# A change to a kernel

A Trainium2 kernel in Tile for eight cores. Each change is traced through the code before it is run; then its result is given, and at the end why.

## The inputs

From the reference program:

~~~python
D_MODEL = 1024
BATCH = 1
SEQ = 256
DEPTH = 2
GRID_W = 64
CTX_LEN = 256
ROPE_THETA = 10000.0
NORM_EPS = 1e-6
LB_FLOOR = 1e-30
Q_BLOCK = 128
CHUNK = 64
DA_HEADS = 4
DA_QK_DIM = 64
DA_V_DIM = 2 * DA_QK_DIM
HG_HEADS = 4
HG_K_DIM = 64
HG_V_DIM = 64
GD_HEADS = 4
GD_K_DIM = 64
GD_V_DIM = 64
GD_CONV = 3
FFN_CONV = 3
D_FF = 2816
DA_QK_W = DA_HEADS * 2 * DA_QK_DIM
DA_V_W = DA_HEADS * DA_V_DIM
HG_K_W = HG_HEADS * HG_K_DIM
HG_V_W = HG_HEADS * HG_V_DIM
GD_K_W = GD_HEADS * GD_K_DIM
GD_V_W = GD_HEADS * GD_V_DIM
MIX_W = DA_V_W + HG_V_W + GD_V_W
IN_SPLIT = (DA_QK_W, DA_QK_W, DA_V_W, HG_K_W, HG_V_W, 2 * HG_K_W, HG_V_W,
            2 * GD_K_W + GD_V_W, 2 * GD_HEADS, 2 * GD_HEADS, GD_V_W)
IN_COLS = sum(IN_SPLIT)
F32 = jnp.float32
kernel_name = "hybrid_diffattn_hgrn2_gdn_convffn_dit"
_drawn_inputs = setup_float32
def setup_float32(seed: int = 0) -> dict:
    key = jax.random.key(0)
    ks = jax.random.split(key, 24)
    def nrm(k, shape, s):
        return jax.random.normal(k, shape, F32) * s
    dt = jnp.exp(jax.random.uniform(ks[15], (DEPTH, 2, GD_HEADS), F32, math.log(1e-3), math.log(1e-1)))
    return {
        'x': nrm(ks[0], (BATCH, SEQ, D_MODEL), 1.0),
        'c': nrm(ks[1], (BATCH, D_MODEL), 1.0),
        'ctx': nrm(ks[2], (BATCH, CTX_LEN, D_MODEL), 1.0),
        'c_ctx': nrm(ks[3], (D_MODEL,), 1.0),
        'ada_w': nrm(ks[4], (DEPTH, D_MODEL, 6 * D_MODEL), 0.5 * D_MODEL ** -0.5),
        'ada_b': nrm(ks[5], (DEPTH, 6 * D_MODEL), 0.01),
        'norm_g': 1.0 + nrm(ks[6], (DEPTH, 4, D_MODEL), 0.02),
        'w_in': nrm(ks[7], (DEPTH, D_MODEL, IN_COLS), D_MODEL ** -0.5),
        'w_out': nrm(ks[8], (DEPTH, MIX_W, D_MODEL), MIX_W ** -0.5),
        'da_lambda': nrm(ks[9], (DEPTH, 4, DA_QK_DIM), 0.1),
        'da_subln_g': 1.0 + nrm(ks[10], (DEPTH, DA_V_DIM), 0.02),
        'hg_lb_logits': nrm(ks[11], (DEPTH, 2, HG_K_W), 0.1),
        'hg_norm_g': 1.0 + nrm(ks[12], (DEPTH, HG_V_DIM), 0.02),
        'gd_conv_w': nrm(ks[13], (DEPTH, GD_CONV, 2 * GD_K_W + GD_V_W), GD_CONV ** -0.5),
        'gd_a_log': jnp.log(jax.random.uniform(ks[14], (DEPTH, 2, GD_HEADS), F32, 1.0, 16.0)),
        'gd_dt_bias': dt + jnp.log(-jnp.expm1(-dt)),
        'gd_norm_g': 1.0 + nrm(ks[16], (DEPTH, GD_V_DIM), 0.02),
        'ffn_w_up': nrm(ks[17], (DEPTH, D_MODEL, 2 * D_FF), D_MODEL ** -0.5),
        'ffn_conv_w': nrm(ks[18], (DEPTH, FFN_CONV, 2 * D_FF), FFN_CONV ** -0.5),
        'ffn_conv_b': nrm(ks[19], (DEPTH, 2 * D_FF), 0.01),
        'ffn_w_down': nrm(ks[20], (DEPTH, D_FF, D_MODEL), D_FF ** -0.5),
    }
def setup_float32(seed=0):
    import zlib
    import numpy as np
    out = dict(_drawn_inputs(seed))
    spreads = {}
    factors = {'norm_g': 2.873,
     'da_lambda': 4.228,
     'da_subln_g': 8.0,
     'hg_lb_logits': 8.0,
     'hg_norm_g': 8.0,
     'gd_norm_g': 8.0,
     'ffn_conv_b': 8.0}
    for name, (base, spread) in spreads.items():
        noise = np.random.default_rng([zlib.crc32(name.encode()), seed]).standard_normal(out[name].shape)
        drawn = base * np.exp(spread * noise) if base else spread * noise
        out[name] = jnp.asarray(drawn.astype(out[name].dtype))
    for name, factor in factors.items():
        out[name] = (out[name] * factor).astype(out[name].dtype)
    return out
def setup_inputs():
    return {k: jnp.asarray(v).astype(jnp.bfloat16) for k, v in setup_float32(0).items()}
~~~

## The kernel

This version passes the check below. Parts that the changes do not touch are left out, as marked.

~~~python
# ... lines 1 to 4 stand in the diff
from concourse import mybir
BF = mybir.dt.bfloat16
F32 = mybir.dt.float32
U8 = mybir.dt.uint8
AF = mybir.ActivationFunctionType
OP = mybir.AluOpType
AX = mybir.AxisListType
G8 = [list(range(8))]
EPS = 1e-6
LEV = [1, 2, 4, 8, 16, 32, 64]
FT = [(0, 128), (128, 128), (256, 96)]
def input_shard_spec():
    ax = ("core_a", "core_b", "hbm")
    return {
        "ada_w": (None, None, ax),
        "ada_b": (None, ax),
        "ffn_w_down": (None, ax, None),
    }
def _tables():
# ... lines 24 to 28 left out
    PL = np.zeros((2, 128, 2, 256), np.float32)
# ... lines 30 to 44 left out
    rows, cols = tok // 64, tok % 64
# ... lines 46 to 62 left out
    t["mu"] = np.ascontiguousarray(mx.transpose(2, 1, 0))
    s = np.arange(128)
    t["incl"] = (s[:, None] <= s[None, :]).astype(np.float32).astype(bf)
    sel = np.zeros((128, 4, 64), np.float32)
    for R in range(8):
        for i in range(16):
            for c in range(4):
                sel[R * 16 + i, c, c * 16 + i] = 1
    t["sel"] = sel.astype(bf)
# ... lines 72 to 87 stand in the diff
    nc = tc.nc
    V, A, PE, PO, SP = nc.vector, nc.scalar, nc.tensor, nc.gpsimd, nc.sync
    pid = nc.partition_id()
    d = pid % 2
    h = pid // 2
    tabs = {k: nc.inline_tensor(v, name="tab_" + k) for k, v in _tables().items()}
    with (
        tc.sbuf_pool(name="cst", bufs=1) as cp,
        tc.sbuf_pool(name="wts", bufs=1) as wp,
        tc.sbuf_pool(name="act", bufs=1) as ap,
        tc.sbuf_pool(name="tmp", bufs=2) as tp,
        tc.psum_pool(name="psp", bufs=1) as pp,
        tc.manual_schedule(engines={mybir.EngineType.SP, mybir.EngineType.Pool}),
    ):
# ... lines 102 to 112 left out
        def ps(st=None):
            st = stream(st)
            return pp.tile([128, 512], F32, name=nm("ps"), tag="ps" + st, bufs=NB[st])
        def psb(st=None):
            st = stream(st)
            return pp.tile([128, 1024], BF, name=nm("psb"), tag="ps" + st, bufs=NB[st])
        def T(shape, dt=BF, name="t", pool=None, tag=None):
            return (pool or ap).tile(shape, dt, name=nm(name), tag=tag or name)
        def mm(out, lhsT, rhs, start=True, stop=True):
            return PE.matmul(out, lhsT, rhs, start=start, stop=stop)
        cond = cp.tile([16, 128], BF, name="cond")
        SP.dma_start(out=cond[0:8, :], in_=ins["c"][0].rearrange("(k p) -> k p", p=128))
        SP.dma_start(out=cond[8:16, :], in_=ins["c_ctx"][:].rearrange("(k p) -> k p", p=128))
        xo = ap.tile([64, 1024], BF, name="xo_in", tag="send")
        for src, r0 in ((ins["x"], 0), (ins["ctx"], 32)):
            for c in range(2):
                A.dma_start(
# ... lines 130 to 138 stand in the diff
            for hf in range(2):
                SP.dma_start(
                    out=w[:, hf * 4:hf * 4 + 4, :],
                    in_=ins["ada_w"][l].rearrange("(k p) n -> p k n", p=128)[:, hf * 4:hf * 4 + 4, :])
            adaw.append(w)
        load_ada(0)
        adab = cp.tile([12, 128], BF, name="adab")
        SP.dma_start(out=adab[:], in_=ins["ada_b"][:, :].rearrange("l (j p) -> (l j) p", p=128))
        ngr = cp.tile([64, 128], BF, name="ngr")
        SP.dma_start(out=ngr[:], in_=ins["norm_g"][:, :, :].rearrange("l m (k p) -> (l m k) p", p=128))
# ... lines 149 to 151 left out
        def load_in(l):
            wi = ins["w_in"][l].rearrange("(k p) n -> p k n", p=128)
            wa = wp.tile([128, 8, 128], BF, name=f"wa{l}", tag="wa")
            wr = wp.tile([128, 8, 128], BF, name=f"wr{l}", tag="wr")
            wg = wp.tile([128, 8, 192], BF, name=f"wg{l}", tag="wg")
            wb = wp.tile([128, 8, 322], BF, name=f"wb{l}", tag="wb")
            wab = wp.tile([128, 8, 16], BF, name=f"wab{l}", tag="wab")
# ... lines 159 to 167 stand in the diff
            wi = ins["w_in"][l].rearrange("(k p) n -> p k n", p=128)
            for j in range(2):
                SP.dma_start(out=W[l]["wa"][:, :, j * 64:j * 64 + 64], in_=wi[:, :, bass.ds(pid * 64 + 512 * j, 64)])
        def load_gate(l):
            wi = ins["w_in"][l].rearrange("(k p) n -> p k n", p=128)
            wgate = wp.tile([128, 8, 512], BF, name=f"wgate{l}", tag="wgate")
            SP.dma_start(out=wgate[:, :, 0:256], in_=wi[:, :, 2560:2816])
            SP.dma_start(out=wgate[:, :, 256:512], in_=wi[:, :, 3600:3856])
            W[l].update(wgate=wgate)
        def load_wo(l, dep=None):
# ... lines 178 to 180 left out
            for q in range(2):
                SP.dma_start(out=wo[:, q * 4:q * 4 + 4, :], in_=ins["w_out"][l].rearrange("(k p) n -> p k n", p=128)[:, q * 4:q * 4 + 4, :])
            W[l].update(wo=wo)
        def load_ffn(l, dep=None):
# ... lines 185 to 189 left out
            up = ins["ffn_w_up"][l].rearrange("(k p) n -> p k n", p=128)
            for j in range(2):
                SP.dma_start(out=wu[:, :, j * 352:j * 352 + 352], in_=up[:, :, bass.ds(pid * 352 + 2816 * j, 352)])
            for i, (o, n) in enumerate(FT):
                SP.dma_start(out=wd[0:n, i, :], in_=ins["ffn_w_down"][l, o:o + n, :])
# ... lines 195 to 209 stand in the diff
        lpb = cp.tile([128, 2, 256], BF, name="lpb")
        lbl = cp.tile([128, 2, 64], BF, name="lbl")
        gdab = cp.tile([128, 2, 2], BF, name="gdab")
        hgn = cp.tile([64, 2, 64], BF, name="hgn")
        gdn = cp.tile([64, 2, 64], BF, name="gdn")
        dan = cp.tile([64, 2, 128], BF, name="dan")
        D = SP.dma_start
        D(out=gcr[:], in_=ins["gd_conv_w"].rearrange("l j (q x) -> (l j) q x", q=3)[:, :, bass.ds(h * 64, 64)])
        load_in(0)
        def load_more(dep):
            gated(W[0]["wa"][0:1, 0, 0:1], dep)
            gated(tf[0:1, 0:1], dep)
            load_qk(0)
# ... lines 223 to 229 stand in the diff
            D(out=fcr[0:6], in_=ins["ffn_conv_w"].rearrange("l j (g x) -> (l j) g x", g=2)[:, :, bass.ds(pid * 352, 352)])
            D(out=fcr[6:8], in_=ins["ffn_conv_b"].rearrange("l (g x) -> l g x", g=2)[:, :, bass.ds(pid * 352, 352)])
# ... lines 232 to 238 stand in the diff
            load_ffn(0)
            load_in(1)
            load_qk(1)
# ... lines 242 to 249 stand in the diff
            p = ps()
# ... lines 251 to 260 stand in the diff
        PE.transpose(p0[:, 32:96], ngr[:], ident[0:64, 0:64])
        condT = cp.tile([128, 2, 8], BF, name="condT")
        V.tensor_copy(condT[:].rearrange("p w k -> p (w k)"), p0[:, 0:16])
        adabT = cp.tile([128, 12], F32, name="adabT")
        V.tensor_copy(adabT[:], p0[:, 16:28])
        ngT = cp.tile([128, 2, 4, 8], F32, name="ngT")
# ... lines 267 to 269 left out
        def conditioning(l):
            pt = ps()
            for j in range(6):
                for k in range(8):
                    mm(pt[:, j * 2:j * 2 + 2], adaw[l][:, k, j * 128:j * 128 + 128], condT[:, :, k], start=(k == 0), stop=(k == 7))
            mymod = cp.tile([128, 6, 2], F32, name=f"mymod{l}")
            V.tensor_tensor(mymod[:], pt[:, 0:12].rearrange("p (j w) -> p j w", w=2),
                            adabT[:, l * 6:l * 6 + 6].unsqueeze(2).to_broadcast([128, 6, 2]), OP.add)
            ev = cp.tile([128, 8, 12], F32, name=f"modT{l}")
# ... lines 279 to 283 left out
            for st in range(2):
                gs = cp.tile([128, 8, 2], F32, name=f"gs{l}{st}")
                V.tensor_scalar(gs[:], mod(l, 3 * st + 1), 1.0, None, OP.add)
                V.tensor_tensor(gs[:], gs[:], ngT[:, l, 2 * st, :].unsqueeze(2).to_broadcast([128, 8, 2]), OP.mult)
# ... lines 288 to 290 left out
        def gate_rows(l, st):
            g = T([128, 8, 2], F32, "gtmp", tp)
            V.tensor_tensor(g[:], mod(l, 3 * st + 2), ngT[:, l, 2 * st + 1, :].unsqueeze(2).to_broadcast([128, 8, 2]), OP.mult)
            gb = T([128, 8, 64], BF, "gbtmp", tp)
            V.tensor_copy(gb[:].rearrange("p k (w t) -> p k w t", w=2), g[:].unsqueeze(3).to_broadcast([128, 8, 2, 32]))
            pt = psb("D")
            for k in range(8):
                PE.transpose(pt[0:64, k * 128:k * 128 + 128], gb[:, k, :], ident[:])
            r = cp.tile([64, 1024], BF, name=f"gate{l}{st}")
            V.tensor_copy(r[:], pt[0:64, :])
# ... lines 301 to 313 stand in the diff
            for k in range(8):
                PE.transpose(pt[:, k * n:k * n + n], xn[0:n, k * 128:k * 128 + 128], ident[0:n, 0:n])
            return pt
        def mod_gather(l, st, n, name, pt):
            ho = T([128, 8, 64], BF, name + "o", tp)
            nw = n // 32
            tmp = T([128, 512], F32, "modtmp", tag="lab")
            gv = GS[l, st][:, :, 0:nw].unsqueeze(3).to_broadcast([128, 8, nw, 32])
            sv = mod(l, 3 * st)[:, :, 0:nw].unsqueeze(3).to_broadcast([128, 8, nw, 32])
            tv = tmp[:, 0:8 * n].rearrange("p (k w t) -> p k w t", k=8, w=nw)
            V.tensor_tensor(tv, pt[:, 0:8 * n].rearrange("p (k w t) -> p k w t", k=8, w=nw), gv, OP.mult)
            hov = ho[:].rearrange("p k t -> p (k t)")[:, 0:8 * n]
            V.tensor_tensor(hov.rearrange("p (k w t) -> p k w t", k=8, w=nw), tv, sv, OP.add)
# ... lines 327 to 340 left out
        def conv3(pv, w, n, ncol, out, bias=None):
            if bias is None:
                A.activation(out, pv, AF.Copy, scale=w(1))
            else:
                A.activation(out, pv, AF.Identity, scale=w(1), bias=bias)
            s = ncol // 256
            o3 = out.rearrange("p (s t) -> p s t", s=s)
# ... lines 348 to 366 stand in the diff
            p1 = psb("D")
            fcw = cp.tile([128, 3, 2, 8], F32, name="fcw")
            V.memset(fcw[:], 0.0)
            for i, (o, n) in enumerate(FT):
                for g in range(2):
                    PE.transpose(p1[0:n, (i * 2 + g) * 8:(i * 2 + g) * 8 + 8], fcr[:, g, o:o + n], ident[0:8, 0:8])
                V.tensor_copy(fcw[0:n, i].rearrange("p g r -> p (g r)"), p1[0:n, i * 16:i * 16 + 16])
            coef = []
            for l in range(2):
# ... lines 376 to 380 left out
                V.tensor_reduce(sm[:], pr[:], AX.X, OP.add)
                A.activation(sm[:], sm[:], AF.Exp)
                lam = T([128, 1], F32, "lam", tp)
                V.tensor_tensor(lam[:], sm[:, 0:1], sm[:, 1:2], OP.subtract)
# ... lines 385 to 397 left out
            lb1 = cp.tile([128, 64], F32, name="lb1")
            V.tensor_tensor(lb1[:], e01[:, 1, :], sme[:], OP.mult)
            lb1m = cp.tile([128, 64], F32, name="lb1m")
            V.tensor_scalar(lb1m[:], lb1[:], -1.0, 1.0, OP.mult, OP.add)
            lb1f = cp.tile([128, 64], F32, name="lb1f")
            V.tensor_scalar(lb1f[:], lb1[:], 1e-30, None, OP.max)
            return fcw, coef, lb1m, lb1f
        for l in range(2):
            w = W[l]
            lam_init = 0.8 - 0.6 * math.exp(-0.3 * l)
            hown, hTt = (hown0, hTt0) if l == 0 else mod_gather(l, 0, 64, "hT", norm_part(64))
            hP = hTt[:].rearrange("p w k r t -> p k w (r t)")
            hN = hTt[:].rearrange("p w k r (c i) -> p k w c r i", c=2)
            if l == 1:
                load_ffn(1, hTt[0:1, 0, 0, 0, 0:1])
            for j in range(4):
                PO.tensor_copy(w["wr"][:, :, j * 32:j * 32 + 32], w["wa"][:, :, (j ^ 1) * 32:(j ^ 1) * 32 + 32])
            PO.tensor_copy(w["wb"][:, :, 320:322].unsqueeze(3), w["wab"][:].rearrange("p k (a x) -> p k a x", a=2)[:, :, :, bass.ds(d * 4 + h, 1)])
# ... lines 416 to 453 stand in the diff
                mm(pR[:, 0:256], w["wr"][:, k, :], hP[:, k, 0], start=(k == 0), stop=(k == 7))
            qT = T([64, 512], BF, "qT")
            kT = T([64, 512], BF, "kT")
            t1 = T([128, 256], F32, "t1")
            t2 = T([128, 256], F32, "t2")
            V.tensor_tensor(t1[:], pA[:, 0:256], rope[:, 0, :], OP.mult)
            V.tensor_tensor(t2[:], pR[:, 0:256], rope[:, 1, :], OP.mult)
            qn_ = lambda b: qT[:, b * 256:b * 256 + 256].rearrange("p (c r i) -> p r c i", r=8, c=2)
            pv_ = lambda a: a.rearrange("p (r c i) -> p r c i", r=8, c=2)
            V.tensor_tensor(qn_(0), pv_(t1[0:64]), pv_(t2[0:64]), OP.add)
            V.tensor_tensor(kT[:, 0:256], t1[64:128], t2[64:128], OP.add)
            A.activation(qn_(1), pv_(pA[0:64, 256:512]), AF.Copy, scale=0.125)
            A.activation(kT[:, 256:512], pA[64:128, 256:512], AF.Copy)
            pg = ps("D")
            nown = 64 if l == 0 else 32
# ... lines 469 to 534 stand in the diff
                A.activation(egr[b * 64:b * 64 + 64, :], pgr[b * 64:b * 64 + 64, b * 256:b * 256 + 256], AF.Exp)
            gq, gk, gkb = (T([128, 256], BF, n) for n in ("gq", "gk", "gkb"))
            for i, dst in enumerate((gq, gk, gkb)):
                p = ps("A")
                for b in range(2):
                    for j in range(2):
                        mm(p[b * 64:b * 64 + 64, 0:256], xf[:, b * 2 + j, i * 64:i * 64 + 64], pm[:, j, :], start=(j == 0), stop=(j == 1))
                (A.copy if i == 1 else V.tensor_copy)(dst[:], p[:, 0:256])
            xt = T([128, 4, 256], BF, "xt")
            for b in range(2):
                p = ps("A")
                for c in range(2):
                    for j in range(2):
                        mm(p[:, c * 256:c * 256 + 256], pm[:, j, c * 128:c * 128 + 128], xf[:, b * 2 + j, 64:320], start=(j == 0), stop=(j == 1))
                (A.copy if b == 1 else V.tensor_copy)(xt[:, b * 2:b * 2 + 2, :].rearrange("p c e -> p (c e)"), p[:])
# ... lines 550 to 553 left out
                p = ps("A")
# ... lines 555 to 568 left out
                p = ps("A")
# ... lines 570 to 576 left out
                p = ps("A")
# ... lines 578 to 582 left out
                    py = ps("A")
# ... lines 584 to 589 left out
                    pz = ps("A")
# ... lines 591 to 612 left out
                p = ps("A")
# ... lines 614 to 618 left out
                p = ps("A")
# ... lines 620 to 624 left out
            p = ps("A")
# ... lines 626 to 629 left out
            p = ps("A")
# ... lines 631 to 634 left out
            p = ps("A")
# ... lines 636 to 644 left out
            p = ps("A")
# ... lines 646 to 649 left out
            V.tensor_tensor(qw[0:64], qg[0:64], p[0:64, 0:256], OP.subtract)
            if l == 0:
                V.tensor_tensor(qw[64:128, 128:256], qg[64:128, 128:256], p[64:128, 128:256], OP.subtract)
# ... lines 653 to 655 left out
            for b in blks:
                p = ps("A")
                for c in (2 * b, 2 * b + 1):
                    o_ = p[:, (c % 2) * 64:(c % 2) * 64 + 64]
                    mm(o_, SCT[:, c, :], uw[:, c, 0:64], start=True, stop=(c == 2))
# ... lines 661 to 690 stand in the diff
                v = lambda t: t.rearrange("p (n u x) -> p n u x", u=2, x=B)
                bv, ev = v(hb[:]), v(E[:, li, :])
                ref = bv[:, :, 0, B - 1:B]
                nb = 128 // B
                V.tensor_tensor(ev[:, :, 0, :], ref.to_broadcast([128, nb, B]), bv[:, :, 0, :], OP.subtract)
                V.tensor_tensor(ev[:, :, 1, :], bv[:, :, 1, :], ref.to_broadcast([128, nb, B]), OP.subtract)
            hb2 = r3(hb[:])
            V.tensor_tensor(r3(E[:, 7, :]), hb2[:, :, 127:128].to_broadcast([128, 2, 128]), hb2, OP.subtract)
            PO.tensor_copy(E[:, 8, :], hb[:])
            Eb = T([128, 9, 256], BF, "Eb")
            A.activation(Eb[:], E[:], AF.Exp)
            el = T([128, 2], F32, "el")
            A.activation(el[:], hb2[:, :, 127], AF.Exp)
            QE = T([128, 8, 256], BF, "QE")
            KE = T([128, 8, 256], BF, "KE")
            bl = lambda a, n: a[:].unsqueeze(1).to_broadcast([128, n, 256])
            V.tensor_tensor(KE[:], Eb[:, 0:8, :], bl(hk, 8), OP.mult)
# ... lines 708 to 747 left out
            for b in blks:
                p = ps("H")
                for c in (2 * b, 2 * b + 1):
                    o_ = p[:, (c % 2) * 64:(c % 2) * 64 + 64]
# ... lines 752 to 761 left out
            for qt in range(nch):
                lo = 0 if qt < 2 else 256
                nk = 512 - lo
                pS = ps("D")
# ... lines 766 to 771 left out
                ptp = psb("D")
# ... lines 773 to 776 left out
                pO = ps("D")
                for c in range(nk // 128):
                    mm(pO[:, 0:128], PT[:, c * 128:c * 128 + 128], vda[:, lo // 128 + c, :], start=(c == 0), stop=(c == nk // 128 - 1))
                V.reciprocal(sm[:], sm[:])
                V.tensor_tensor(sm[:], sm[:], coef[l][:], OP.mult)
                A.activation(send[:, qt, 0:128], pO[:, 0:128], AF.Copy, scale=sm[:])
            rx = T([64, 8, 256], BF, "rx", tag="Eb")
            with tc.collective(replica_groups=G8, shared_outs=[rx[:]], sems=1) as cc:
                (recv,) = cc.sems
                inc = cc.remote_dma_broadcast_einops(rx[0:nown], send[:, 0:nch, :], remote_sem=recv, rearrange="R (S i) c f -> S (c i) R f")
                cc.wait_inc(recv, inc, acquire=[rx[:]])
            sd = T([64, 4, 256], F32, "sd", tag="QE")
            rv = rx[0:nown].rearrange("p (h d) f -> p h d f", d=2)
            V.tensor_tensor(sd[0:nown], rv[:, :, 0, :], rv[:, :, 1, :], OP.add)
            sqo = T([64, 4, 256], F32, "sqo", tag="KE")
            A.activation(sqo[0:nown], sd[0:nown], AF.Square)
# ... lines 793 to 803 stand in the diff
            V.scalar_tensor_tensor(mixn[0:nown, 0:512].rearrange("p (h e) -> p h e", h=4), da_o[0:nown], 1.0 - lam_init,
                                   dan[0:nown, l, :].unsqueeze(1).to_broadcast([nown, 4, 128]), OP.mult, OP.mult)
            for i in range(2):
                th = T([64, 4, 64], F32, "th", tp)
                V.tensor_tensor(th[0:nown], sd[0:nown, :, 128 + 64 * i:192 + 64 * i], ro[0:nown, :, 2 + i:3 + i].to_broadcast([nown, 4, 64]), OP.mult)
                V.tensor_tensor(mixn[0:nown, 512 + 256 * i:768 + 256 * i].rearrange("p (h e) -> p h e", h=4), th[0:nown], gate[0:nown, i], OP.mult)
            pt = psb()
            for k in range(8):
                PE.transpose(pt[:, k * nown:k * nown + nown], mixn[0:nown, k * 128:k * 128 + 128], ident[0:nown, 0:nown])
            mT = T([128, 512], BF, "mT")
            V.tensor_copy(mT[:, 0:8 * nown], pt[:, 0:8 * nown])
            def add_normed(pm2, st):
                s2_ = T([64, 2], F32, "s2_", tp)
                junk = T([64, 1024], BF, "junk", tag="KE")
                for hf in range(2):
# ... lines 819 to 827 stand in the diff
                    V.scalar_tensor_tensor(tmp[0:nown, hs], pm2[hf][0:nown, :], rr[0:nown], GB[l, st][0:nown, hs], OP.mult, OP.mult)
                    V.tensor_tensor(xr[0:nown, hs], xr[0:nown, hs], tmp[0:nown, hs], OP.add)
            pmx = [ps(), ps()]
            for hf in range(2):
# ... lines 832 to 837 stand in the diff
                load_wo(1, fTt[0:1, 0, 0:1])
            fT = fTt[:].rearrange("p r (k c i) -> p k c r i", k=8, c=nch)
            acts = []
            for i, (o, n) in enumerate(FT):
                us = []
                for gv in range(2):
                    p = ps()
                    for k in range(8):
                        mm(nat(p, n, nt), w["wu"][:, k, gv * 352 + o:gv * 352 + o + n], fT[:, k], start=(k == 0), stop=(k == 7))
                    u = T([128, 512], F32, "fu", tag=(("cv", "cv2"), ("qk", "sq"))[gv][i % 2])
# ... lines 848 to 854 stand in the diff
            ff = T([128, 4, 1024], BF, "ff", tag="bigA")
            for c in range(nch):
                for hf in range(2):
                    p = ps()
                    for i, (o, n) in enumerate(FT):
                        mm(p[:], acts[i][0:n, c * 128:c * 128 + 128], w["wd"][0:n, i, hf * 512:hf * 512 + 512], start=(i == 0), stop=(i == 2))
                    (A.copy if hf else V.tensor_copy)(ff[:, c, hf * 512:hf * 512 + 512], p[:])
# ... lines 862 to 864 left out
                inc = cc.remote_dma_broadcast_einops(rf[:, 0:nch, :], ff[:, 0:nch, :], remote_sem=recv, rearrange="R (S i) c f -> S (R i) c f")
                cc.wait_inc(recv, inc, acquire=[rf[:]])
            pf = [ps(), ps()]
# ... lines 868 to 874 stand in the diff
            xa = T([32, 8, 512], BF, "xa", tag=("bigA", "bigB")[hf])
            with tc.collective(replica_groups=G8, shared_outs=[xa[:]], sems=1) as cc:
                (recv,) = cc.sems
                inc = cc.remote_dma_broadcast_einops(xa[:], xb[:, hf * 512:hf * 512 + 512], remote_sem=recv, repeat="R p c -> S p R c")
                cc.wait_inc(recv, inc, acquire=[xa[:]])
            for c in range(2):
                (SP if c else A).dma_start(
                    out=outs[0][0, c * 128:c * 128 + 128, hf * 512:hf * 512 + 512].rearrange("(r i) f -> i r f", i=16),
                    in_=xa[c * 16:c * 16 + 16, :, :])
~~~

## The check

Each version is built for the chip and then run in the instruction-level simulator with its race detector on. The run must end, and the outputs must be finite and agree with the reference within bounds. A version can fail by a data race, a semaphore race, a deadlock, NaN or inf, wrong values, a read of memory that it has not written, or a refusal by the build. The simulator fills memory that was never written with NaN and refuses most reads of bytes that still belong to an earlier tile. Tile gives a tile its slot at its first write; tiles of one tag take their slots in the order in which the code first writes them, while other ready work may be reordered; a deadlock over slots is found when the kernel is built.

## Change 1, to the kernel above

~~~diff
--- before.py
+++ after.py
@@ -1,4 +1,5 @@
 import math
+from contextlib import ExitStack
 import numpy as np
 import ml_dtypes
 import concourse.bass as bass
@@ -72,16 +73,17 @@
     ds = np.zeros((2, 128, 2), np.float32)
     ds[0, :, 0] = 1
     ds[1, :, 1] = -1
-    tb = np.zeros((2, 128, 1536), np.float32)
+    tb = np.zeros((2, 128, 2048), np.float32)
     tb[:, :, 0:512] = PM.reshape(2, 128, 512)
     tb[:, :, 512:1024] = PN.reshape(2, 128, 512)
-    tb[:, :, 1024:1152] = t["ident"].astype(np.float32)
-    tb[:, :, 1152:1280] = t["incl"].astype(np.float32)
-    tb[:, :, 1280:1536] = sel.reshape(128, 256)
-    tf = np.zeros((2, 128, 1026), np.float32)
-    tf[:, :, 0:512] = PL.reshape(2, 128, 512)
-    tf[:, :, 512:1024] = t["rope"].reshape(128, 512)
-    tf[:, :, 1024:1026] = ds
+    tb[:, :, 1024:1536] = PL.reshape(2, 128, 512)
+    tb[:, :, 1536:1664] = t["ident"].astype(np.float32)
+    s = np.arange(128)
+    tb[:, :, 1664:1792] = np.where(s[:, None] <= s[None, :], 3e38, -1e30)
+    tb[:, :, 1792:2048] = sel.reshape(128, 256)
+    tf = np.zeros((2, 128, 514), np.float32)
+    tf[:, :, 0:512] = t["rope"].reshape(128, 512)
+    tf[:, :, 512:514] = ds
     tu = np.concatenate([mh.reshape(128, -1), mx.reshape(128, -1), t["mu"].reshape(128, -1)], 1)
     return {"tb": tb.astype(bf), "tf": tf, "tu": np.ascontiguousarray(tu)}
 def kernel(tc, ins, outs):
@@ -130,9 +132,9 @@
                     out=xo[r0 + c * 16:r0 + c * 16 + 16, :],
                     in_=src[0, bass.ds(pid * 16 + c * 128, 16), :],
                 )
-        tb = cp.tile([128, 1536], BF, name="tb")
-        A.dma_start(out=tb[:, 1024:1280], in_=tabs["tb"][0, :, 1024:1280])
-        ident = tb[:, 1024:1152]
+        tb = cp.tile([128, 2048], BF, name="tb")
+        A.dma_start(out=tb[:, 1536:1792], in_=tabs["tb"][0, :, 1536:1792])
+        ident = tb[:, 1536:1664]
         adaw = []
         def load_ada(l):
             w = wp.tile([128, 8, 768], BF, name=f"adaw{l}", tag="adaw")
@@ -159,9 +161,9 @@
             for j in range(3):
                 SP.dma_start(out=wg[:, :, j * 64:j * 64 + 64], in_=wi[:, :, bass.ds(h * 64 + (2816 + 256 * j), 64)])
             SP.dma_start(out=wb[:, :, 0:128], in_=wi[:, :, bass.ds(h * 128 + 1024, 128)])
-            SP.dma_start(out=wb[:, :, 128:192], in_=wi[:, :, bass.ds(h * 64 + 1536, 64)])
-            SP.dma_start(out=wb[:, :, 192:256], in_=wi[:, :, bass.ds(d * 256 + h * 64 + 2048, 64)])
-            SP.dma_start(out=wb[:, :, 256:320], in_=wi[:, :, bass.ds(h * 64 + 1792, 64)])
+            SP.dma_start(out=wb[:, :, 192:256], in_=wi[:, :, bass.ds(h * 64 + 1536, 64)])
+            SP.dma_start(out=wb[:, :, 256:320], in_=wi[:, :, bass.ds(d * 256 + h * 64 + 2048, 64)])
+            SP.dma_start(out=wb[:, :, 128:192], in_=wi[:, :, bass.ds(h * 64 + 1792, 64)])
             SP.dma_start(out=wab[:], in_=wi[:, :, 3584:3600])
             W[l].update(wa=wa, wr=wr, wg=wg, wb=wb, wab=wab)
         def load_qk(l):
@@ -195,15 +197,15 @@
             W[l].update(wu=wu, wd=wd)
         fcr = cp.tile([8, 2, 352], BF, name="fcr")
         gcr = cp.tile([6, 3, 64], BF, name="gcr")
-        tf = cp.tile([128, 1026], F32, name="tf")
+        tf = cp.tile([128, 514], F32, name="tf")
         tu = cp.tile([128, 2240], U8, name="tu")
         pm = tb[:, 0:512].rearrange("p (j t) -> p j t", j=2)
         pn = tb[:, 512:1024].rearrange("p (j t) -> p j t", j=2)
-        incl = tb[:, 1152:1280]
-        sel = tb[:, 1280:1536].rearrange("p (c t) -> p c t", c=4)
-        pl = tf[:, 0:512].rearrange("p (j t) -> p j t", j=2)
-        rope = tf[:, 512:1024].rearrange("p (j t) -> p j t", j=2)
-        dsel = tf[:, 1024:1026]
+        pl = tb[:, 1024:1536].rearrange("p (j t) -> p j t", j=2)
+        capm = tb[:, 1664:1792]
+        sel = tb[:, 1792:2048].rearrange("p (c t) -> p c t", c=4)
+        rope = tf[:, 0:512].rearrange("p (j t) -> p j t", j=2)
+        dsel = tf[:, 512:514]
         mh = tu[:, 0:448].rearrange("p (l t) -> p l t", l=7)
         mx = tu[:, 448:1344].rearrange("p (l t) -> p l t", l=7)
         mu = tu[:, 1344:2240].rearrange("p (l t) -> p l t", l=7)
@@ -223,7 +225,7 @@
             D(out=tf[:], in_=tabs["tf"][bass.ds(d, 1)].squeeze(0))
             D(out=gdab[:, :, 0], in_=ins["gd_a_log"][:, bass.ds(d, 1), bass.ds(h, 1)].rearrange("l a b -> (l a b)").partition_broadcast(128))
             D(out=gdab[:, :, 1], in_=ins["gd_dt_bias"][:, bass.ds(d, 1), bass.ds(h, 1)].rearrange("l a b -> (l a b)").partition_broadcast(128))
-            D(out=tb[:, 0:1024], in_=tabs["tb"][bass.ds(d, 1)].squeeze(0)[:, 0:1024])
+            D(out=tb[:, 0:1536], in_=tabs["tb"][bass.ds(d, 1)].squeeze(0)[:, 0:1536])
             D(out=tu[:], in_=tabs["tu"][:, :])
             D(out=lbl[:], in_=ins["hg_lb_logits"][:, bass.ds(d, 1), bass.ds(h * 64, 64)].rearrange("l a e -> l (a e)").partition_broadcast(128))
             D(out=lpb[:], in_=ins["da_lambda"].rearrange("l a e -> l (a e)").partition_broadcast(128))
@@ -232,7 +234,7 @@
             D(out=hgn[:], in_=ins["hg_norm_g"][:, :].partition_broadcast(64))
             D(out=gdn[:], in_=ins["gd_norm_g"][:, :].partition_broadcast(64))
             D(out=dan[:], in_=ins["da_subln_g"][:, :].partition_broadcast(64))
-            D(out=tb[:, 1280:1536], in_=tabs["tb"][0, :, 1280:1536])
+            D(out=tb[:, 1792:2048], in_=tabs["tb"][0, :, 1792:2048])
             load_gate(0)
             load_ada(1)
             load_wo(0)
@@ -242,8 +244,15 @@
             load_gate(1)
         mhalf = cp.tile([128, 16], F32, name="mhalf")
         PO.memset(mhalf[:], -0.5)
-        def rsqrt(out, in_, n, cols=1):
-            PO.tensor_tensor(out, in_, mhalf[0:n, 0:cols], OP.pow)
+        epst = cp.tile([128, 1], F32, name="epst")
+        V.memset(epst[:], EPS)
+        def rsqrt(out, in_, n, scale):
+            A.activation(in_, in_, AF.Ln, scale=scale, bias=epst[0:n])
+            return A.activation(out, in_, AF.Exp, scale=-0.5)
+        def use_set(name, after):
+            with tc.issue_after(after.ins):
+                return A.preload_act_table_set(name)
+        LNEXP, SILU = "natural_log_exp_and_others", "silu_and_others"
         wz = cp.tile([128, 256], BF, name="wz")
         V.memset(wz[:], 0.0)
         def warm(n, width=256):
@@ -251,10 +260,8 @@
             for _ in range(n):
                 mm(p[:, 0:width], wz[:, 0:128], wz[:, 0:width])
         warm(26)
-        sg = T([16, 128], F32, "condsg")
-        A.activation(sg[:], cond[:], AF.Sigmoid)
         condb = T([16, 128], BF, "condb")
-        V.tensor_tensor(condb[:], sg[:], cond[:], OP.mult)
+        A.activation(condb[:], cond[:], AF.Silu)
         p0 = psb()
         PE.transpose(p0[:, 0:16], condb[:], ident[0:16, 0:16])
         PE.transpose(p0[:, 16:28], adab[:], ident[0:12, 0:12])
@@ -301,13 +308,16 @@
             GB[l, st] = r
         xr = ap.tile([64, 1024], F32, name="xr")
         V.tensor_copy(xr[:], xo[:])
-        def norm_part(n):
+        def norm_part(n, first=False):
             ss = T([64, 1], F32, "ss", tp)
             junk = T([64, 1024], BF, "junk", tag="KE")
             A.activation(junk[0:n], xr[0:n], AF.Square, accum_out=ss[0:n])
-            V.tensor_scalar(ss[0:n], ss[0:n], 1.0 / 1024, EPS, OP.mult, OP.add)
             rs = T([64, 1], F32, "rs", tp)
-            rsqrt(rs[0:n], ss[0:n], n)
+            if first:
+                V.tensor_scalar(ss[0:n], ss[0:n], 1.0 / 1024, EPS, OP.mult, OP.add)
+                PO.tensor_tensor(rs[0:n], ss[0:n], mhalf[0:n, 0:1], OP.pow)
+            else:
+                use_set(SILU, rsqrt(rs[0:n], ss[0:n], n, 1.0 / 1024))
             xn = T([64, 1024], BF, "xn", tag="QE")
             V.tensor_scalar(xn[0:n], xr[0:n], rs[0:n], None, OP.mult)
             pt = psb("D")
@@ -348,19 +358,18 @@
             p3 = pv.rearrange("p (s t) -> p s t", s=s)
             V.scalar_tensor_tensor(o3[:, :, 1:256], p3[:, :, 0:255], w(0), o3[:, :, 1:256], OP.mult, OP.add)
             V.scalar_tensor_tensor(o3[:, :, 0:255], p3[:, :, 1:256], w(2), o3[:, :, 0:255], OP.mult, OP.add)
-        xn0 = norm_part(64)
+        xn0 = norm_part(64, True)
         conditioning(0)
         hown0, hTt0 = mod_gather(0, 0, 64, "hT", xn0)
         load_more(hown0[0:1, 0, 0:1])
         p1 = psb()
         PE.transpose(p1[:, 64:70], gcr[:].rearrange("r q e -> r (q e)")[:, 0:128], ident[0:6, 0:6])
-        PE.transpose(p1[0:64, 70:76], gcr[:, 2, :], ident[0:6, 0:6])
+        for b in range(2):
+            PE.transpose(p1[b * 64:b * 64 + 64, 70:76], gcr[:, 2, :], ident[0:6, 0:6])
         gcw = cp.tile([128, 2, 6], F32, name="gcw")
         V.tensor_copy(gcw[:, 0, :], p1[:, 64:70])
-        V.tensor_copy(gcw[0:64, 1, :], p1[0:64, 70:76])
-        negA = cp.tile([128, 2], F32, name="negA")
-        A.activation(negA[:], gdab[:, :, 0], AF.Exp)
-        V.tensor_scalar(negA[:], negA[:], -1.0, None, OP.mult)
+        V.tensor_copy(gcw[:, 1, :], p1[:, 70:76])
+        expA = cp.tile([128, 2], F32, name="expA")
         dtb = cp.tile([128, 2], F32, name="dtb")
         V.tensor_copy(dtb[:], gdab[:, :, 1])
         def late_consts():
@@ -416,38 +425,36 @@
             pA, pR, pG1, pG2 = ps("D"), ps("D"), ps("H"), ps("H")
             nat = lambda t, n, m=512: t[0:n, 0:m].rearrange("p (c r i) -> p c r i", r=8, i=16)
             for wb_ in range(2):
-                for pg_, n_, o_ in ((pG1, 128, 0), (pG2, 64, 128)):
-                    for k in range(8):
-                        mm(pg_[0:n_, wb_ * 256:wb_ * 256 + 256].rearrange("p (c r i) -> p c r i", c=2, r=8), w["wg"][:, k, o_:o_ + n_], hN[:, k, wb_], start=(k == 0), stop=(k == 7))
+                for k in range(8):
+                    mm(pG1[:, wb_ * 256:wb_ * 256 + 256].rearrange("p (c r i) -> p c r i", c=2, r=8), w["wg"][:, k, 0:128], hN[:, k, wb_], start=(k == 0), stop=(k == 7))
+                for k in range(8):
+                    mm(pG2[wb_ * 64:wb_ * 64 + 64, 0:256].rearrange("p (c r i) -> p c r i", c=2, r=8), w["wg"][:, k, 128:192], hN[:, k, wb_], start=(k == 0), stop=(k == 7))
             pB = [ps("A") for _ in range(4)]
             for c in range(4):
                 for k in range(8):
                     mm(pB[c][:, 0:322], hP[:, k, c // 2, (c % 2) * 128:(c % 2) * 128 + 128], w["wb"][:, k, :], start=(k == 0), stop=(k == 7))
+            cv = T([128, 512], F32, "cv")
+            cv2 = T([128, 256], F32, "cv2")
+            conv3(pG1[:], lambda j: gcw[:, 0, l * 3 + j:l * 3 + j + 1], 128, 512, cv[:])
+            conv3(pG2[:, 0:256], lambda j: gcw[:, 1, l * 3 + j:l * 3 + j + 1], 128, 256, cv2[:])
+            qks = T([128, 512], BF, "qks")
+            vs = T([128, 256], BF, "vs")
+            po_ = lambda t: t.rearrange("p (r c i) -> p r c i", r=8, c=2)
+            no_ = lambda t: t.rearrange("p (c r i) -> p r c i", r=8, c=2)
+            for b in range(2):
+                ws = slice(b * 256, b * 256 + 256)
+                A.activation(po_(qks[:, ws]), no_(cv[:, ws]), AF.Silu)
+            A.activation(po_(vs[:]), no_(cv2[:]), AF.Silu)
             vda = T([128, 4, 128], BF, "vda")
-            qfz = T([128, 4, 128], F32, "qfz")
+            zf = T([128, 4, 128], F32, "qfz")
             sgm = T([128, 4, 128], F32, "sgm")
+            qkh = T([128, 4, 128], BF, "qkh")
             xf = T([128, 4, 320], BF, "xf")
-            ab = T([128, 4, 2], F32, "ab")
             for c in range(4):
-                A.activation(sgm[:, c, :], pB[c][:, 128:256], AF.Sigmoid)
-                V.tensor_copy(qfz[:, c, 0:64], pB[c][:, 128:192])
-                V.tensor_copy(ab[:, c, :], pB[c][:, 320:322])
-                V.tensor_copy(vda[:, c, :], pB[c][:, 0:128])
-                V.tensor_copy(xf[:, c, 256:320], pB[c][:, 256:320])
-            beta = T([128, 4], F32, "beta")
-            A.activation(beta[:], ab[:, :, 1], AF.Sigmoid)
-            cv = T([128, 512], F32, "cv")
-            cv2 = T([64, 512], F32, "cv2")
-            conv3(pG1[:], lambda j: gcw[:, 0, l * 3 + j:l * 3 + j + 1], 128, 512, cv[:])
-            conv3(pG2[0:64, :], lambda j: gcw[0:64, 1, l * 3 + j:l * 3 + j + 1], 64, 512, cv2[:])
-            qks = T([128, 512], BF, "qks")
-            vs = T([64, 512], BF, "vs")
-            for wb_ in range(2):
-                ws = slice(wb_ * 256, wb_ * 256 + 256)
-                po_ = lambda t: t[:, ws].rearrange("p (r c i) -> p r c i", r=8, c=2)
-                no_ = lambda t: t[:, ws].rearrange("p (c r i) -> p r c i", r=8, c=2)
-                A.activation(po_(qks), no_(cv), AF.Silu)
-                A.activation(po_(vs), no_(cv2), AF.Silu)
+                V.tensor_copy(zf[:, c, 0:66], pB[c][:, 256:322])
+                A.activation(qkh[:, c, 0:64], pB[c][:, 192:256], AF.Silu)
+                V.tensor_copy(xf[:, c, 256:320], pB[c][:, 128:192])
+                A.copy(vda[:, c, :], pB[c][:, 0:128])
             for k in range(8):
                 mm(pA[:].rearrange("p (w t) -> p w t", w=2), w["wa"][:, k, :], hP[:, k], start=(k == 0), stop=(k == 7))
             for k in range(8):
@@ -469,66 +476,78 @@
             for k in range(8):
                 mm(pg[0:nown, :], hown[:, k, 0:nown], w["wgate"][:, k, :], start=(k == 0), stop=(k == 7))
             gate = T([64, 2, 4, 64], F32, "gate")
-            A.activation(gate[0:nown].rearrange("p a b e -> p (a b e)"), pg[0:nown, :], AF.Silu)
+            last_silu = A.activation(gate[0:nown].rearrange("p a b e -> p (a b e)"), pg[0:nown, :], AF.Silu)
             for i, gn in enumerate((hgn, gdn)):
                 V.tensor_tensor(gate[0:nown, i], gate[0:nown, i], gn[0:nown, l, :].unsqueeze(1).to_broadcast([nown, 4, 64]), OP.mult)
             send = T([128, 4, 256], BF, "send")
             pt = psb("A")
             pt2 = psb("A")
             for c in range(4):
+                b, j = c // 2, c % 2
                 PE.transpose(pt[:, c * 128:c * 128 + 128], qks[:, c * 128:c * 128 + 128], ident[:])
-                PE.transpose(pt2[:, c * 64:c * 64 + 64], vs[:, c * 128:c * 128 + 128], ident[0:64, 0:64])
-            qk = T([128, 4, 2, 64], F32, "qk")
-            V.tensor_copy(qk[:].rearrange("p c a e -> p (c a e)"), pt[:, 0:512])
+            for c in range(4):
+                b, j = c // 2, c % 2
+                hb_ = slice(b * 64, b * 64 + 64)
+                PE.transpose(pt2[:, c * 64:c * 64 + 64], vs[hb_, j * 128:j * 128 + 128], ident[hb_, hb_])
+            es = ExitStack()
+            es.enter_context(tc.issue_after(use_set(LNEXP, last_silu).ins))
+            if l == 0:
+                A.activation(expA[:], gdab[:, :, 0], AF.Exp)
+            def logsig(dst, src, tmp):
+                A.activation(tmp, src, AF.Abs)
+                A.activation(tmp, tmp, AF.Exp, scale=-1.0)
+                A.activation(tmp, tmp, AF.Ln, bias=1.0)
+                V.scalar_tensor_tensor(dst, src, 0.0, tmp, OP.min, OP.subtract)
+            V.tensor_scalar(zf[:, :, 64], zf[:, :, 64], dtb[:, l:l + 1], -1.0, OP.add, OP.mult)
+            lsab = T([128, 4, 2], F32, "lsab")
+            tab_ = T([128, 4, 2], F32, "tab_")
+            logsig(lsab[:], zf[:, :, 64:66], tab_[:])
+            la = T([128, 4], F32, "la")
+            V.tensor_scalar(la[:], lsab[:, :, 0], expA[:, l:l + 1], None, OP.mult)
+            beta = T([128, 4], F32, "beta")
+            A.activation(beta[:], lsab[:, :, 1], AF.Exp)
+            la2 = T([128, 2, 2, 2], BF, "la2")
+            V.tensor_copy(la2[:, 0].rearrange("p b j -> p (b j)"), la[:])
+            V.tensor_tensor(la2[:, 1].rearrange("p b j -> p (b j)"), la[:], la2[:, 0].rearrange("p b j -> p (b j)"), OP.subtract)
+            pgr, pgc = ps("A"), ps("A")
+            for cc_ in range(2):
+                for j in range(2):
+                    mm(pgc[:, cc_ * 4:cc_ * 4 + 4].rearrange("p (a b) -> p a b", a=2), pl[:, j, cc_ * 128:cc_ * 128 + 128], la2[:, :, :, j], start=(j == 0), stop=(j == 1))
+            for b in range(2):
+                for j in range(2):
+                    for hl in range(2):
+                        mm(pgr[:, b * 256:b * 256 + 256], la2[:, hl, b, j:j + 1].to_broadcast([128, 128]), pl[:, j, :], start=(j + hl == 0), stop=(j + hl == 2))
             sq = T([128, 4, 2, 64], F32, "sq")
-            A.activation(sq[:], qk[:], AF.Square)
+            A.activation(sq[:].rearrange("p c a e -> p (c a e)"), pt[:, 0:512], AF.Square)
             ssq = T([128, 4, 2], F32, "ssq")
             V.tensor_reduce(ssq[:], sq[:], AX.X, OP.add)
-            V.tensor_scalar(ssq[:], ssq[:], EPS, None, OP.add)
             rsq = T([128, 4, 2], F32, "rsq")
-            rsqrt(rsq[:].rearrange("p c a -> p (c a)"), ssq[:].rearrange("p c a -> p (c a)"), 128, 8)
+            rsqrt(rsq[:], ssq[:], 128, 1.0)
             rkb = T([128, 4], F32, "rkb")
             V.tensor_tensor(rkb[:], rsq[:, :, 1], beta[:], OP.mult)
-            V.tensor_scalar(rsq[:, :, 0], rsq[:, :, 0], 0.125, None, OP.mult)
             bc = lambda a: a.unsqueeze(2).to_broadcast([128, 4, 64])
-            V.tensor_tensor(xf[:, :, 0:64], qk[:, :, 0, :], bc(rsq[:, :, 0]), OP.mult)
-            V.tensor_tensor(xf[:, :, 64:128], qk[:, :, 1, :], bc(rsq[:, :, 1]), OP.mult)
-            V.tensor_tensor(xf[:, :, 128:192], qk[:, :, 1, :], bc(rkb[:]), OP.mult)
+            pq = pt[:, 0:512].rearrange("p (c a e) -> p c a e", c=4, a=2)
+            V.tensor_tensor(xf[:, :, 64:128], pq[:, :, 1, :], bc(rsq[:, :, 1]), OP.mult)
+            V.tensor_tensor(xf[:, :, 128:192], pq[:, :, 1, :], bc(rkb[:]), OP.mult)
             V.tensor_tensor(xf[:, :, 192:256], pt2[:, 0:256].rearrange("p (c e) -> p c e", c=4), bc(beta[:]), OP.mult)
-            ax_ = T([128, 4], F32, "ax")
-            V.tensor_scalar(ax_[:], ab[:, :, 0], dtb[:, l:l + 1], None, OP.add)
-            aa = T([128, 4], F32, "aa")
-            V.scalar_tensor_tensor(aa[:], ax_[:], -1.0, ax_[:], OP.mult, OP.max)
-            A.activation(aa[:], aa[:], AF.Exp, scale=-1.0)
-            A.activation(aa[:], aa[:], AF.Ln, bias=1.0)
-            V.scalar_tensor_tensor(aa[:], ax_[:], 0.0, aa[:], OP.max, OP.add)
-            la = T([128, 4], F32, "la")
-            V.tensor_scalar(la[:], aa[:], negA[:, l:l + 1], None, OP.mult)
-            lab = T([128, 4, 128], F32, "lab")
-            PO.tensor_copy(lab[:], la[:].unsqueeze(2).to_broadcast([128, 4, 128]))
-            pgr, pgc = ps("A"), ps("A")
-            for b in range(2):
-                for j in range(2):
-                    mm(pgr[:, b * 256:b * 256 + 256], lab[:, b * 2 + j, :], pl[:, j, :], start=(j == 0), stop=(j == 1))
-                for cc_ in range(2):
-                    for j in range(2):
-                        c = b * 2 + cc_
-                        mm(pgc[:, c:c + 1], pl[:, j, cc_ * 128:cc_ * 128 + 128], la[:, b * 2 + j:b * 2 + j + 1], start=(j == 0), stop=(j == 1))
-            gcol = T([128, 4], F32, "gcol")
-            V.tensor_copy(gcol[:], pgc[:, 0:4])
+            V.scalar_tensor_tensor(xf[:, :, 0:64], pq[:, :, 0, :], 0.125, bc(rsq[:, :, 0]), OP.mult, OP.mult)
+            ngcol = T([128, 4], F32, "gcol")
+            pgcv = pgc[:, 0:8].rearrange("p (c a b) -> p c a b", c=2, a=2)
+            ngv = ngcol[:].rearrange("p (b c) -> p c b", c=2)
+            V.tensor_scalar(ngv, pgcv[:, :, 0, :], -1.0, None, OP.mult)
+            V.tensor_tensor(ngv, ngv, pgcv[:, :, 1, :], OP.subtract)
             dec = T([128, 4, 128], F32, "dec")
             pgr3 = pgr[:].rearrange("p (c t) -> p c t", c=4)
+            V.tensor_tensor(dec[:], pgr3, capm.unsqueeze(1).to_broadcast([128, 4, 128]), OP.min)
+            decb = T([128, 4, 128], BF, "decb")
             for c in range(4):
-                V.tensor_scalar(dec[:, c, :], pgr3[:, c, :], gcol[:, c:c + 1], 0.0, OP.subtract, OP.min)
-            decb = T([128, 4, 128], BF, "decb")
-            A.activation(decb[:], dec[:], AF.Exp)
-            V.tensor_tensor(decb[:], decb[:], incl[:].unsqueeze(1).to_broadcast([128, 4, 128]), OP.mult)
+                A.activation(decb[:, c, :], dec[:, c, :], AF.Exp, bias=ngcol[:, c:c + 1])
             egc = T([128, 4], F32, "egc")
-            A.activation(egc[:], gcol[:], AF.Exp)
+            A.activation(egc[:], ngcol[:], AF.Exp, scale=-1.0)
             egl = T([128, 4], F32, "egl")
             A.activation(egl[:], pgr3[:, :, 127], AF.Exp)
             kde = T([128, 4], F32, "kde")
-            V.tensor_tensor(kde[:], pgr3[:, :, 127], gcol[:], OP.subtract)
+            V.tensor_tensor(kde[:], pgr3[:, :, 127], ngcol[:], OP.add)
             A.activation(kde[:], kde[:], AF.Exp)
             egr = T([128, 256], BF, "egr")
             for b in range(2):
@@ -661,30 +680,34 @@
                     if c != 2:
                         mm(o_, gb_(qw, c), SG[c], start=False, stop=True)
                 A.copy(oo[:, 2 * b:2 * b + 2, 64:128], p[:, 0:128].rearrange("p (c e) -> p c e", e=64))
-            qkh = T([128, 4, 128], BF, "qkh")
-            V.tensor_tensor(qkh[:, :, 0:64], qfz[:, :, 0:64], sgm[:, :, 0:64], OP.mult)
             lf = T([128, 4, 64], F32, "lf")
-            s2 = sgm[:, :, 64:128]
+            tk = T([128, 4, 64], F32, "tk")
+            s2 = sgm[:, :, 0:64]
+            logsig(lf[:], zf[:, :, 0:64], tk[:])
+            A.activation(s2, lf[:], AF.Exp)
             KS = float(2.0 ** 40)
             if l == 0:
                 V.tensor_scalar(qkh[:, :, 64:128], s2, -1.0, 1.0, OP.mult, OP.add)
                 V.tensor_scalar(lf[:], s2, 1e-30, None, OP.add)
             else:
                 b4 = lambda a: a[:].unsqueeze(1).to_broadcast([128, 4, 64])
-                tk = T([128, 4, 64], F32, "tk")
                 V.tensor_scalar(tk[:], s2, -1.0, 1.0, OP.mult, OP.add)
                 V.tensor_tensor(qkh[:, :, 64:128], tk[:], b4(lb1m), OP.mult)
                 V.tensor_tensor(lf[:], s2, b4(lb1m), OP.mult)
                 V.tensor_tensor(lf[:], lf[:], b4(lb1f), OP.add)
             A.activation(lf[:], lf[:], AF.Ln, scale=KS)
             V.tensor_scalar(lf[:], lf[:], -40.0 * math.log(2.0), None, OP.add)
+            lf2 = T([128, 2, 4, 64], BF, "lf2")
+            V.tensor_copy(lf2[:, 0], lf[:])
+            V.tensor_tensor(lf2[:, 1], lf[:], lf2[:, 0], OP.subtract)
             hq, hk = T([128, 256], BF, "hq"), T([128, 256], BF, "hk")
             hb = T([128, 256], F32, "hb")
-            for i, (src, mat, dst) in enumerate(((lf, pl, hb), (qkh[:, :, 0:64], pm, hq), (qkh[:, :, 64:128], pm, hk))):
+            for i, (srcs, mat, dst) in enumerate((((lf2[:, 0], lf2[:, 1]), pl, hb), ((qkh[:, :, 0:64],), pm, hq), ((qkh[:, :, 64:128],), pm, hk))):
                 p = ps("H")
                 for b in range(2):
-                    for j in range(2):
-                        mm(p[b * 64:b * 64 + 64, 0:256], src[:, b * 2 + j, :], mat[:, j, :], start=(j == 0), stop=(j == 1))
+                    jobs = [(src, j) for src in srcs for j in range(2)]
+                    for n_, (src, j) in enumerate(jobs):
+                        mm(p[b * 64:b * 64 + 64, 0:256], src[:, b * 2 + j, :], mat[:, j, :], start=(n_ == 0), stop=(n_ == len(jobs) - 1))
                 (A.copy if i == 2 else V.tensor_copy)(dst[:], p[:, 0:256])
             E = T([128, 9, 256], F32, "E")
             for li, B in enumerate(LEV):
@@ -793,11 +816,9 @@
             so = T([64, 4, 4], F32, "so")
             V.tensor_reduce(so[0:nown].rearrange("p h s -> p (h s)"), sqo[0:nown].rearrange("p h (s e) -> p (h s) e", e=64), AX.X, OP.add)
             V.tensor_tensor(so[0:nown, :, 0], so[0:nown, :, 0], so[0:nown, :, 1], OP.add)
-            V.tensor_scalar(so[0:nown, :, 0:1], so[0:nown, :, 0:1], 1.0 / 128, EPS, OP.mult, OP.add)
-            V.tensor_scalar(so[0:nown, :, 2:4], so[0:nown, :, 2:4], 1.0 / 64, EPS, OP.mult, OP.add)
-            V.tensor_copy(so[0:nown, :, 1], so[0:nown, :, 0])
+            V.tensor_scalar(so[0:nown, :, 0:1], so[0:nown, :, 0:1], 0.5, None, OP.mult)
             ro = T([64, 4, 4], F32, "ro")
-            rsqrt(ro[0:nown].rearrange("p h s -> p (h s)"), so[0:nown].rearrange("p h s -> p (h s)"), nown, 16)
+            rsqrt(ro[0:nown], so[0:nown], nown, 1.0 / 64)
             mixn = T([64, 1024], BF, "mixn", tag="sgm")
             da_o = T([64, 4, 128], F32, "da_o", tag="qfz")
             V.tensor_tensor(da_o[0:nown], sd[0:nown, :, 0:128], ro[0:nown, :, 0:1].to_broadcast([nown, 4, 128]), OP.mult)
@@ -819,9 +840,8 @@
                     A.activation(junk[0:nown, hf * 512:hf * 512 + 512], pm2[hf][0:nown, :], AF.Square, accum_out=s2_[0:nown, hf:hf + 1])
                 s1_ = T([64, 1], F32, "s1_", tp)
                 V.tensor_tensor(s1_[0:nown], s2_[0:nown, 0:1], s2_[0:nown, 1:2], OP.add)
-                V.tensor_scalar(s1_[0:nown], s1_[0:nown], 1.0 / 1024, EPS, OP.mult, OP.add)
                 rr = T([64, 1], F32, "rr", tp)
-                rsqrt(rr[0:nown], s1_[0:nown], nown)
+                rsqrt(rr[0:nown], s1_[0:nown], nown, 1.0 / 1024)
                 tmp = T([64, 1024], F32, "xtmp", tag="E")
                 for hf in range(2):
                     hs = slice(hf * 512, hf * 512 + 512)
@@ -832,6 +852,7 @@
                 for k in range(8):
                     mm(pmx[hf][0:nown, :], mT[:, k * nown:k * nown + nown], w["wo"][:, k, hf * 512:hf * 512 + 512], start=(k == 0), stop=(k == 7))
             add_normed(pmx, 0)
+            es.close()
             _, fTt = mod_gather(l, 1, nown, "fT", norm_part(nown))
             nt = nch * 128
             if l == 0:
@@ -848,7 +869,7 @@
                     conv3(p[0:n, 0:nt], lambda j: fcw[0:n, i, gv, l * 3 + j:l * 3 + j + 1], n, nt, u[0:n, 0:nt], bias=fcw[0:n, i, gv, 6 + l:7 + l])
                     us.append(u)
                 sl_ = T([128, 512], F32, "fsl", tag=("lab", "dec")[i % 2])
-                A.activation(sl_[0:n, 0:nt], us[0][0:n, 0:nt], AF.Silu)
+                last_silu = A.activation(sl_[0:n, 0:nt], us[0][0:n, 0:nt], AF.Silu)
                 a_ = T([128, 512], BF, f"fa{i}")
                 V.tensor_tensor(a_[0:n, 0:nt], sl_[0:n, 0:nt], us[1][0:n, 0:nt], OP.mult)
                 acts.append(a_)
@@ -868,7 +889,8 @@
             for hf in range(2):
                 for c in range(nch):
                     mm(pf[hf][0:nown, :], sel[:, c, 0:nown], rf[:, c, hf * 512:hf * 512 + 512], start=(c == 0), stop=(c == nch - 1))
-            add_normed(pf, 1)
+            with tc.issue_after(use_set(LNEXP, last_silu).ins):
+                add_normed(pf, 1)
         xb = ap.tile([32, 1024], BF, name="xb")
         V.tensor_copy(xb[:], xr[0:32])
         for hf in range(2):
~~~

### Trace

1. Hunks in order.
 - Import: ExitStack.
 - Tables: `tb` grows to 2048 bf16 columns and `tf` shrinks to 514 fp32. `PL` moves into bf16 `tb`, and `incl` gives way to `capm`.
 - Loads: new `ident` columns; `wb` column blocks permuted.
 - `rsqrt` becomes Ln then Exp on ScalarE. New: `epst`, `use_set`. `condb` comes from a direct Silu.
 - `norm_part(first)`. `gcw[:,1]` is filled on 128 partitions. `negA` becomes `expA`.
 - `pG2`, `cv2`, `vs` become 128 partitions by 256, with b on the partitions. `zf`, `qkh` and `xf` are evacuated from `pB`.
 - GDN part: new `pt`/`pt2` transposes, `logsig`, hi/lo `la2`, `ngcol`, `decb`.
 - HGRN part: sigmoid by `logsig`, hi/lo `lf2`.
 - `so`, `add_normed`, `es.close()`, FFN `last_silu`.

2. Tables. Does every `tb` column get written before it is read? The early ScalarE-queue DMA fills 1536:1792 (`ident`, `capm`), `D(out=tb[:, 0:1536]...` fills `pm`, `pn`, `pl`, and the last one fills 1792:2048 (`sel`). These cover 0 to 2048 with no gap. `tf` is loaded whole, with `rope` at 0:512 and `dsel` at 512:514. 3e38 is below the bf16 maximum, so `capm` is finite. Space: `tb` adds 1024 bytes and `tf` drops 2048, a net shrink.

3. `wb` permutation. q (1536) goes to 192:256, f (2048 + d*256) to 256:320, v (1792) to 128:192; 320:322 is still the Pool copy from `wab`. Readers: `zf[:, c, 0:66]` takes 256:322, so f is in 0:64, a in 64, beta in 65. `qkh[:, c, 0:64]` takes silu of 192:256, which equals the former q times sigmoid(q). `xf[:, c, 256:320]` takes v. All three agree.

4. `gcw[:,1]`. For b=0 and b=1 the transposes write `p1[b*64:b*64+64, 70:76]`. Byte 140 is a multiple of 4 and six is even, so the pairs land on aligned words as the Trainium skill's PSUM page demands of 2-byte transposes. Same input rows 0:6, different column groups and different quadrants. All 128 partitions are written before `V.tensor_copy(gcw[:, 1, :], p1[:, 70:76])`.

5. `pG2`. For wb_=0, k=0..7 writes partitions 0:64; wb_=1 writes 64:128. Each contracts K=128, so no row tiling is involved, and the start flag clears only its own two quadrants. `conv3` with ncol=256 gives s=1: each half is one 256-token sequence, as the two segments were before.

6. `vs` transposes. `vs` is now [128, 256] with b on the partitions:
 `PE.transpose(pt2[:, c * 64:c * 64 + 64], vs[hb_, j * 128:j * 128 + 128], ident[hb_, hb_])`
 - c=0: b=0, j=0, input partitions 0:64, output `pt2[:, 0:64]`.
 - c=1: partitions 0:64, output 64:128.
 - c=2: b=1, input partitions 64:128, output 128:192.
 - c=3: the same row half, output 192:256.
 Values: `ident[64:128, 64:128]` is an identity block, and the output column c*64 matches the reader. Is the bank safe? All four write one PSUM tile, 128 partitions, hence the same bank and the same four quadrants. c=0,1 sit on row groups 0-63 and c=2,3 on 64-127, which are different row tiles.

7. Does anything order c=1 against c=2? They are neighbours on TensorE: the loop was split, so the K=128 `pt` transposes, which use every row group, all come before c=0 instead of between the `pt2` ones. Both only write `pt2`, at disjoint columns, so no data dependency makes one wait. Two TensorE writes get queue order only. The Trainium skill's TensorE page says matmuls in different row groups run at once, starting about 4 ns apart. Its PSUM page says two TensorE writes from different row tiles of one tiling mode into one bank and quadrant collide, and that software must keep them apart. No printed line does so. Before the change `vs` sat on partitions 0:64 for all c, with a single row tile.

8. Could another line separate them? `pt2 = psb("A")` is one tile with no second bank for b=1, and `use_set(LNEXP, last_silu)` is on ScalarE only. The printed output loop `for b in blks` takes a fresh `p = ps("A")` per b, so its row halves have separate banks; `pt2` does not. The suspicion stands: a PSUM bank conflict.

9. `logsig` and the gates. `zf[:, :, 64]` becomes -(z+dt), so its logsig is -softplus, and times `expA` gives the former `la`. `beta = exp(logsig)` is sigmoid. `expA` is written at l=0 and kept in `cp` for l=1.

10. `la2`/`pgc`/`pgr`. `la2[:, hl, b, j]` holds hi then lo. `pgc` columns are cc*4 + hl*2 + b; `pgcv` splits (c a b), and `ngv` maps to b*2+c, matching the `pgr3` index. `pgr` starts at j+hl=0 and stops at 2: four matmuls per b, and b=1 starts only after b=0 has ended, so the cleared bits hurt nothing. Each VectorE operation has one PSUM input.

11. Decay. `min(pgr, capm)`, then Exp with bias `ngcol`: kept entries give g_t - g_s, masked ones exp(-1e30)=0. `egc` uses scale -1 and `kde` adds `ngcol`. Signs are consistent, and no inf arises.

12. HGRN. `s2` is written by Exp before it is read. The `lf2` jobs run n_=0..3 with start at 0 and stop at 3. `so` column 0 is halved, then scaled by 1/64, giving the sum over 128; column 1 is positive and its result is unused in print.

13. Slots and ordering. `pt`, `pt2`, `pgr` and `pgc` may be alive together in stream "A". `pt` and `pt2` are freed by operations that need `beta` and `rsq`, not `pgr`, so no cycle forms whatever the count. The new `issue_after` edges point only to earlier ScalarE instructions. A Silu drifting past the preload concerns table loads, which the Trainium skill says the back end places. Uses of `gcol`, `incl` or `qk` in lines left out cannot be settled.

14. Weighing. Algebra, coverage and slots close. The one open fault is `pt2`, written from row tile 0 and row tile 64 with nothing between c=1 and c=2. It is met in layer 0 before anything downstream. The forecast is a PSUM bank conflict reported as a race; the remaining doubt is whether the detector tracks row tiles inside one engine.

Verdict before the run: it fails with a data race (chance of passing: 33 in 100).

### Result

The version failed with a data race.

~~~text
concourse.bass_interp.WorkerRaceCondition: Worker process crashed during simulation: 1 (exit code 1), 2 (exit code 1), 3 (exit code 1), 4 (exit code 1), 5 (exit code 1), 6 (exit code 1), 7 (exit code 1), 8 (exit code 1)
Worker 1 raised bass_rust.PsumBankConflict: PSUM bank conflict (core 0): PE WRITE(psb_39_510) and the earlier PE WRITE(psb_39_510) both use PSUM bank 0, partitions 0-31, and nothing orders them: the earlier instruction is PE instruction #364 and engine PE is only synchronized with PE instructions through #320. PSUM collision: two Tensor Engine matmuls from different row tiles (stationary operands at SBUF partitions 0 and 64, tiling mode 64x128) write the same PSUM bank quadrant (partitions 0-127 and 0-127) without ordering. The PE array runs different row tiles of one tiling mode concurrently; [cut]
Prior Instruction I-516 :  PE Matmult out=[dt.bfloat16@psb_39_510_set+64:[[1024, 128], [1, 64]]] in=[dt.bfloat16@tb_126_set+1536:[[2048, 64], [1, 64]], dt.bfloat16@vs_25_444_set+128:[[256, 64], [1, 128]]] start_tensor_calc=True stop_tensor_calc=True is_transpose=True tile_size=(64, 128) tile_position=(0, 0) ldweights=False  layer=timed_kernel
Current Instruction I-517 :  PE Matmult out=[dt.bfloat16@psb_39_510_set+128:[[1024, 128], [1, 64]]] in=[dt.bfloat16@tb_126_set+132672:[[2048, 64], [1, 64]], dt.bfloat16@vs_25_444_set+16384:[[256, 64], [1, 128]]] start_tensor_calc=True stop_tensor_calc=True is_transpose=True tile_size=(64, 128) tile_position=(64, 0) ldweights=False  layer=timed_kernel
Prior Instruction Traceback:
File "kernel.py", line 491, in kernel
PE.transpose(pt2[:, c * 64:c * 64 + 64], vs[hb_, j * 128:j * 128 + 128], ident[hb_, hb_])
~~~

## Trying a fix

Steps 6 to 8 found it: I-516 is c=1 at tile_position (0, 0), I-517 is c=2 at (64, 0), both writing psb_39_510. The repair can remove the second row tile; two full K=128 transposes do so without another PSUM slot. The message is cut.

~~~diff
--- before.py
+++ after.py
@@ -484,10 +484,7 @@
             pt2 = psb("A")
             for c in range(4):
-                b, j = c // 2, c % 2
                 PE.transpose(pt[:, c * 128:c * 128 + 128], qks[:, c * 128:c * 128 + 128], ident[:])
-            for c in range(4):
-                b, j = c // 2, c % 2
-                hb_ = slice(b * 64, b * 64 + 64)
-                PE.transpose(pt2[:, c * 64:c * 64 + 64], vs[hb_, j * 128:j * 128 + 128], ident[hb_, hb_])
+            for j in range(2):
+                PE.transpose(pt2[:, j * 128:j * 128 + 128], vs[:, j * 128:j * 128 + 128], ident[:])
             es = ExitStack()
             es.enter_context(tc.issue_after(use_set(LNEXP, last_silu).ins))
@@ -530,5 +527,7 @@
             V.tensor_tensor(xf[:, :, 64:128], pq[:, :, 1, :], bc(rsq[:, :, 1]), OP.mult)
             V.tensor_tensor(xf[:, :, 128:192], pq[:, :, 1, :], bc(rkb[:]), OP.mult)
-            V.tensor_tensor(xf[:, :, 192:256], pt2[:, 0:256].rearrange("p (c e) -> p c e", c=4), bc(beta[:]), OP.mult)
+            V.tensor_tensor(xf[:, :, 192:256].rearrange("p (b j) e -> p b j e", b=2),
+                            pt2[:, 0:256].rearrange("p (j b e) -> p b j e", j=2, b=2),
+                            beta[:].rearrange("p (b j) -> p b j", b=2).unsqueeze(3).to_broadcast([128, 2, 2, 64]), OP.mult)
             V.scalar_tensor_tensor(xf[:, :, 0:64], pq[:, :, 0, :], 0.125, bc(rsq[:, :, 0]), OP.mult, OP.mult)
             ngcol = T([128, 4], F32, "gcol")
~~~

Both `pt2` writes now use all 128 rows, so no second row tile exists, and the number of PSUM tiles stays the same. Transpose j puts b and e at column j*128 + b*64 + e; the reader's view restores c = 2b + j. The new risk is the four-dimensional multiply, a form that `qn_` already uses. The larger doubt is a later fault in accuracy, which the stopped run did not reach. Chance of passing: 73 in 100.

The patched version passed the check.

The run confirms that the patched version passes the simulator's check; it was not run on a chip. The patch cures the fault: both `pt2` writes use the full array height, so no second row tile is left. It gives up the separate half-height transposes and nothing else of the change. Each transpose now reads both halves of `vs`, which one Silu instruction writes anyway. The printed lines show no other place to mend.

## Why change 1 failed

The deciding rule, in the Trainium skill's PSUM page and in the message, is that different row tiles of one tiling mode run concurrently and may not write one bank and quadrant unsynchronised; disjoint columns do not help. Before the change all four `vs` transposes read partitions 0:64, one row tile, so queue order was enough. On a chip the PSUM page reports a collision error or silently wrong sums for two such row-tile matmul writes; this transpose itself was not run there.

The trace in hindsight. The forecast was right. Steps 6 and 7 decided it, and they hold.

The result settles the doubt of step 14: the detector does track row tiles inside one engine. The pass of the patched version, which keeps the other hunks, settles for the simulator that the uses of `gcol`, `incl` and `qk` left open in step 13 break nothing. Step 13's slot conclusion, drawn without the unprinted counts in `NB`, is not needed for the result and is borne out: the failing version itself was built and reached the simulator, and the patched version ran to its end.

To carry over. When a change moves a matmul's or transpose's operands onto different SBUF row groups, check whether TensorE instructions with different row tiles of one tiling mode, adjacent or not, write the same PSUM bank and quadrant with nothing that orders them; disjoint columns do not separate them.
